# A change to a kernel

A Trainium2 kernel in Tile. Each change is traced through the code before it is run; then its result is given, and at the end why.

## The reference

~~~python
import numpy as np
def setup_inputs():
    batch, seq, dim = 32, 512, 1024
    return {
        "x": np.random.randn(batch, seq, dim).astype(np.float32),
        "eps": 1e-5,
    }
def reference(x: np.ndarray, eps: float) -> np.ndarray:
    mean = np.mean(x, axis=-1, keepdims=True)
    var = np.var(x, axis=-1, keepdims=True)
    return ((x - mean) / np.sqrt(var + eps)).astype(np.float32)
import numpy as _np_drawn
_drawn = setup_inputs
def setup_inputs():
    _np_drawn.random.seed(194170406)
    return _drawn()
~~~

## The kernel

This version passes the check below.

~~~python
from contextlib import ExitStack
import concourse.bass as bass
import concourse.tile as tile
from concourse import bass_utils, mybir
from concourse._compat import with_exitstack
@with_exitstack
def kernel_body(
    ctx: ExitStack,
    tc: tile.TileContext,
    x: bass.AP,
    eps: bass.AP,
    out: bass.AP,
):
    nc = tc.nc
    P = nc.NUM_PARTITIONS
    eps_val = float(eps) if not isinstance(eps, bass.AP) else 1e-5
    x2 = x.flatten_outer_dims()
    o2 = out.flatten_outer_dims()
    N, D = x2.shape
    BN_MAX = nc.vector.BN_STATS_FMAX
    assert D % BN_MAX == 0
    NSUB = D // BN_MAX
    K = 4
    rows_per_tile = P * K
    assert N % rows_per_tile == 0
    ntiles = N // rows_per_tile
    xin = ctx.enter_context(tc.tile_pool(name="xin", bufs=6))
    yout = ctx.enter_context(tc.tile_pool(name="yout", bufs=6))
    st = ctx.enter_context(tc.tile_pool(name="st", bufs=4))
    fdt = mybir.dt.float32
    AF = mybir.ActivationFunctionType
    ALU = mybir.AluOpType
    for t in range(ntiles):
        rows = slice(t * rows_per_tile, (t + 1) * rows_per_tile)
        xt = xin.tile([P, K, D], fdt)
        nc.sync.dma_start(out=xt, in_=x2[rows].rearrange("(p k) d -> p k d", p=P))
        stats = st.tile([P, K, NSUB, 6], fdt)
        mv = st.tile([P, K, 2], fdt)
        for k in range(K):
            for s in range(NSUB):
                nc.vector.bn_stats(
                    out=stats[:, k, s, :],
                    in_=xt[:, k, s * BN_MAX : (s + 1) * BN_MAX],
                )
            nc.vector.bn_aggr(out=mv[:, k, :], in_=stats[:, k, :, :])
        negmean = st.tile([P, K], fdt)
        nc.vector.tensor_scalar_mul(out=negmean, in0=mv[:, :, 0], scalar1=-1.0)
        vpe = st.tile([P, K], fdt)
        nc.vector.tensor_scalar(
            out=vpe, in0=mv[:, :, 1], scalar1=eps_val, scalar2=None, op0=ALU.add
        )
        ivar = st.tile([P, K], fdt)
        nc.vector.reciprocal(out=ivar, in_=vpe)
        rstd = st.tile([P, K], fdt)
        nc.scalar.activation(out=rstd, in_=ivar, func=AF.Sqrt, bias=0.0, scale=1.0)
        nmr = st.tile([P, K], fdt)
        nc.gpsimd.tensor_mul(out=nmr, in0=negmean, in1=rstd)
        yt = yout.tile([P, K, D], fdt)
        for k in range(K):
            nc.scalar.activation(
                out=yt[:, k, :],
                in_=xt[:, k, :],
                func=AF.Identity,
                bias=nmr[:, k : k + 1],
                scale=rstd[:, k : k + 1],
            )
        dst = o2[rows].rearrange("(p k) d -> p k d", p=P)
        nc.scalar.dma_start(out=dst, in_=yt)
_INS = ['x', 'eps']
_OUTS = [((32, 512, 1024), 'float32')]
_NUMBERS = {'eps': 1e-05}
def kernel(**inputs):
    import numpy as _np
    import concourse.bacc as _bacc
    import concourse.tile as _tile
    from concourse import mybir as _mybir
    from concourse.bass_utils import run_bass_kernel_spmd as _run
    nc = _bacc.Bacc("TRN2", target_bir_lowering=False, num_devices=1)
    arrays, args = {}, []
    for name in _INS:
        if name in _NUMBERS:
            args.append(_NUMBERS[name])
            continue
        a = _np.ascontiguousarray(inputs[name])
        if a.dtype.kind in "iu":
            a = a.astype(_np.int64)
        arrays[f"in_{name}_dram"] = a
        args.append(nc.dram_tensor(f"in_{name}_dram", a.shape, _mybir.dt.from_np(a.dtype), kind="ExternalInput").ap())
    for i, (shape, dtype) in enumerate(_OUTS):
        dt = _mybir.dt.from_np(_np.dtype(dtype))
        args.append(nc.dram_tensor(f"out_{i}_dram", shape, dt, kind="ExternalOutput").ap())
    with _tile.TileContext(nc) as tc:
        kernel_body(tc, *args)
    r = _run(nc, [arrays], core_ids=[0])
    got = tuple(r.results[0][f"out_{i}_dram"] for i in range(len(_OUTS)))
    return got[0]
~~~

## The check

Each version is built for the chip and then run in the instruction-level simulator with its race detector on. The run must end, and the outputs must be finite and agree with the reference within bounds. A version can fail by a data race, a semaphore race, a deadlock, NaN or inf, wrong values, a read of memory that it has not written, or a refusal by the build. The simulator fills memory that was never written with NaN and refuses most reads of bytes that still belong to an earlier tile. Tile gives a tile its slot at its first write; tiles of one tag take their slots in the order in which the code first writes them, while other ready work may be reordered; a deadlock over slots is found when the kernel is built. The race detector takes semaphore waits and drains, with what follows from them, as order. Queue order serves between TensorE's matmuls and transposes, except in the row-tile case below; on another engine it does not order a compute instruction's write after an earlier compute instruction's read, whatever the distance. It also counts as data races, when nothing orders them, two engines on one PSUM bank and 32-partition quadrant, reads included; two matmuls from different row tiles of one tiling mode into one bank and quadrant; and two Pool instructions in which different Q7 cores both read or both write the same 16 partitions, the cores being counted from each operand's start partition. A wait on an engine's compute instruction covers its earlier compute instructions. Most reads of SBUF or PSUM bytes last written under another tensor's name are refused, padding included.

## Change 1, to the kernel above

~~~diff
--- before.py
+++ after.py
@@ -3,6 +3,8 @@
 import concourse.tile as tile
 from concourse import bass_utils, mybir
 from concourse._compat import with_exitstack
+TILES = (4, 6, 10, 10, 10, 10, 10, 10, 10, 10, 10, 10, 10, 6, 2)
+SLOT, SLOTS = 10, 5
 @with_exitstack
 def kernel_body(
     ctx: ExitStack,
@@ -18,54 +20,147 @@
     o2 = out.flatten_outer_dims()
     N, D = x2.shape
     BN_MAX = nc.vector.BN_STATS_FMAX
-    assert D % BN_MAX == 0
     NSUB = D // BN_MAX
-    K = 4
-    rows_per_tile = P * K
-    assert N % rows_per_tile == 0
-    ntiles = N // rows_per_tile
-    xin = ctx.enter_context(tc.tile_pool(name="xin", bufs=6))
-    yout = ctx.enter_context(tc.tile_pool(name="yout", bufs=6))
-    st = ctx.enter_context(tc.tile_pool(name="st", bufs=4))
+    H = 2 * NSUB
+    assert sum(TILES) * P == N
     fdt = mybir.dt.float32
     AF = mybir.ActivationFunctionType
     ALU = mybir.AluOpType
-    for t in range(ntiles):
-        rows = slice(t * rows_per_tile, (t + 1) * rows_per_tile)
-        xt = xin.tile([P, K, D], fdt)
-        nc.sync.dma_start(out=xt, in_=x2[rows].rearrange("(p k) d -> p k d", p=P))
-        stats = st.tile([P, K, NSUB, 6], fdt)
-        mv = st.tile([P, K, 2], fdt)
+    def sbuf(name, shape):
+        return ctx.enter_context(nc.sbuf_tensor(name, shape, fdt))
+    plan, row, pos = [], 0, 0
+    for K in TILES:
+        at = pos % (SLOT * SLOTS)
+        plan.append((K, row, at, at // SLOT))
+        row += K
+        pos += K
+    ctx.enter_context(tc.tile_critical(no_gpsimd_drain=True))
+    ring = sbuf("ring", [P, SLOT * SLOTS, D])
+    stats = sbuf("stats", [P, SLOT * SLOTS, NSUB, 6])
+    half = sbuf("half", [P, SLOT, 2])
+    dev = sbuf("dev", [P, SLOT, H])
+    ss, nmean, std, rstd, nmr = (
+        sbuf(n, [P, 2, SLOT]) for n in ("ss", "nmean", "std", "rstd", "nmr")
+    )
+    eps_t = sbuf("eps_t", [P, 1])
+    ones = sbuf("ones", [P, SLOT])
+    sem = nc.alloc_semaphore
+    places = sorted({(at, K) for K, row, at, slot in plan})
+    landed = {p: sem(f"landed_{p[0]}_{p[1]}") for p in places}
+    stored = {p: sem(f"stored_{p[0]}_{p[1]}") for p in places}
+    taken, pool, act = sem("taken"), sem("pool"), sem("act")
+    def rows_of(a, row, K):
+        return a[row * P : (row + K) * P].rearrange("(p k) d -> p k d", p=P)
+    owner, wait = {}, []
+    count = {p: 0 for p in places}
+    for t, (K, row, at, slot) in enumerate(plan):
+        gone = sorted({owner[r] for r in range(at, at + K) if r in owner})
+        for g in gone:
+            p = plan[g][2], plan[g][0]
+            if g == gone[-1]:
+                break
+            nc.sync.wait_ge(stored[p], 16 * sum(1 for q in plan[: g + 1] if (q[2], q[0]) == p))
+        dma = nc.sync.dma_start(out=ring[:, at : at + K, :], in_=rows_of(x2, row, K))
+        if gone:
+            p = plan[gone[-1]][2], plan[gone[-1]][0]
+            n = sum(1 for q in plan[: gone[-1] + 1] if (q[2], q[0]) == p)
+            dma._wait_ge(stored[p], 16 * n)
+        dma.then_inc(landed[at, K], 16)
+        owner.update((r, t) for r in range(at, at + K))
+    def statistics(K, at):
         for k in range(K):
             for s in range(NSUB):
-                nc.vector.bn_stats(
-                    out=stats[:, k, s, :],
-                    in_=xt[:, k, s * BN_MAX : (s + 1) * BN_MAX],
+                i = nc.vector.bn_stats(
+                    out=stats[:, at + k, s, :],
+                    in_=ring[:, at + k, s * BN_MAX : (s + 1) * BN_MAX],
                 )
-            nc.vector.bn_aggr(out=mv[:, k, :], in_=stats[:, k, :, :])
-        negmean = st.tile([P, K], fdt)
-        nc.vector.tensor_scalar_mul(out=negmean, in0=mv[:, :, 0], scalar1=-1.0)
-        vpe = st.tile([P, K], fdt)
-        nc.vector.tensor_scalar(
-            out=vpe, in0=mv[:, :, 1], scalar1=eps_val, scalar2=None, op0=ALU.add
+                if k == 0 and s == 0:
+                    i._wait_ge(landed[at, K], 16)
+                if k == 0 and s == 1:
+                    i.then_inc(landed[at, K], -16)
+                if k == K - 1 and s == NSUB - 1:
+                    i.then_inc(taken, 1)
+    for K, row, at, slot in plan:
+        statistics(K, at)
+    npool, after_std, ready = 0, [], []
+    def gp(i, own=None, other=None):
+        nonlocal npool
+        if other is not None:
+            i._wait_ge(*other)
+        elif own:
+            i._wait_ge(pool, own)
+        i.then_inc(pool, 1)
+        npool += 1
+        return npool
+    g = nc.gpsimd
+    gp(g.memset(eps_t[:], eps_val))
+    gp(g.memset(ones[:], 1.0))
+    for t, (K, row, at, slot) in enumerate(plan):
+        b = t % 2
+        parts = stats[:, at : at + K].rearrange("p g s (h c) -> p g (s h) c", h=2)
+        mean4, m2 = parts[:, :, :, 1], parts[:, :, :, 2]
+        nm, d, h = nmean[:, b, :K], dev[:, :K], half[:, :K]
+        n = gp(
+            g.tensor_tensor(out=h, in0=mean4[:, :, 0:2], in1=mean4[:, :, 2:4], op=ALU.add),
+            other=(taken, t + 1),
         )
-        ivar = st.tile([P, K], fdt)
-        nc.vector.reciprocal(out=ivar, in_=vpe)
-        rstd = st.tile([P, K], fdt)
-        nc.scalar.activation(out=rstd, in_=ivar, func=AF.Sqrt, bias=0.0, scale=1.0)
-        nmr = st.tile([P, K], fdt)
-        nc.gpsimd.tensor_mul(out=nmr, in0=negmean, in1=rstd)
-        yt = yout.tile([P, K, D], fdt)
+        n = gp(g.tensor_tensor(out=nm, in0=h[:, :, 0], in1=h[:, :, 1], op=ALU.add), n)
+        n = gp(
+            g.tensor_scalar(out=nm, in0=nm, scalar1=-1.0 / H, scalar2=None, op0=ALU.mult), n
+        )
+        n = gp(
+            g.tensor_tensor(
+                out=d, in0=mean4, in1=nm.unsqueeze(2).to_broadcast([P, K, H]), op=ALU.add
+            ),
+            n,
+        )
+        n = gp(g.tensor_mul(out=d, in0=d, in1=d), n)
+        n = gp(
+            g.tensor_scalar(
+                out=d, in0=d, scalar1=float(D // H), scalar2=None, op0=ALU.mult
+            ),
+            n,
+        )
+        n = gp(g.tensor_tensor(out=d, in0=d, in1=m2, op=ALU.add), n)
+        n = gp(g.tensor_tensor(out=h, in0=d[:, :, 0:2], in1=d[:, :, 2:4], op=ALU.add), n)
+        n = gp(
+            g.tensor_tensor(out=ss[:, b, :K], in0=h[:, :, 0], in1=h[:, :, 1], op=ALU.add), n
+        )
+        after_std.append(n)
+        n = gp(
+            g.tensor_tensor(
+                out=rstd[:, b, :K], in0=ones[:, :K], in1=std[:, b, :K], op=ALU.divide
+            ),
+            other=(act, row + t + 1),
+        )
+        ready.append(
+            gp(g.tensor_mul(out=nmr[:, b, :K], in0=nm, in1=rstd[:, b, :K]), n)
+        )
+    for t, (K, row, at, slot) in enumerate(plan):
+        b = t % 2
+        nc.scalar.activation(
+            out=std[:, b, :K],
+            in_=ss[:, b, :K],
+            func=AF.Sqrt,
+            bias=eps_t[:],
+            scale=1.0 / D,
+        )._wait_ge(pool, after_std[t]).then_inc(act, 1)
         for k in range(K):
-            nc.scalar.activation(
-                out=yt[:, k, :],
-                in_=xt[:, k, :],
+            i = nc.scalar.activation(
+                out=ring[:, at + k, :],
+                in_=ring[:, at + k, :],
                 func=AF.Identity,
-                bias=nmr[:, k : k + 1],
-                scale=rstd[:, k : k + 1],
-            )
-        dst = o2[rows].rearrange("(p k) d -> p k d", p=P)
-        nc.scalar.dma_start(out=dst, in_=yt)
+                bias=nmr[:, b, k : k + 1],
+                scale=rstd[:, b, k : k + 1],
+            ).then_inc(act, 1)
+            if k == 0:
+                i._wait_ge(pool, ready[t])
+        nc.scalar.dma_start(
+            out=rows_of(o2, row, K), in_=ring[:, at : at + K, :]
+        )._wait_ge(act, row + K + t + 1).then_inc(stored[at, K], 16)
+    for p in places:
+        n = sum(1 for q in plan if (q[2], q[0]) == p)
+        nc.sync.wait_ge(stored[p], 16 * n)
 _INS = ['x', 'eps']
 _OUTS = [((32, 512, 1024), 'float32')]
 _NUMBERS = {'eps': 1e-05}
~~~

### Trace

1. The diff, hunk by hunk.
- Constants `TILES`, `SLOT, SLOTS = 10, 5`: variable tile sizes, a 50-row ring.
- The pools go. `ring`, `stats`, `half`, `dev`, `ss`, `nmean`, `std`, `rstd`, `nmr`, `eps_t`, `ones` become raw SBUF tensors inside `tile_critical`.
- Semaphores: `landed`/`stored` per place, plus `taken`, `pool`, `act`.
- Sync: loads with waits on `stored`. Vector: `bn_stats` only, with a `-16` on `landed`.
- GpSimd: combines the statistics, 11 ops per tile. Scalar: Sqrt, in-place Identity, stores. Sync: final waits.

2. Shapes. `TILES` is 4, 6, eleven 10s, 6, 2: the sum is 128, and 128·128 = 16384 = N. The `at` values are t0 0, t1 4, t2 10, t3 20, t4 30, t5 40, t6 0, t7 10, t8 20, t9 30, t10 40, t11 0, t12 10, t13 20, t14 26. No tile runs over row 50. There are nine places, hence 18+3 = 21 semaphores, against the 256 on the core, of which some are reserved.

3. Space. With `NSUB` = 2 (the four-part merge and `H` = 4 fit 512-wide chunks): ring 50·1024·4 = 204800, stats 50·12·4 = 2400, half 80, dev 160, five small tensors 5·80 = 400, eps_t 4, ones 40. The total is 207884 bytes. The Trainium skill's SBUF page gives about 208 KiB usable, so about 5,000 bytes remain; padding each of eleven tensors to 32 bytes adds under 200. It fits.

4. Does a load overwrite rows not yet stored? t6 covers 0..9, owners t0 and t1: `nc.sync.wait_ge` takes `stored[0,4]` at 16 and the DMA itself `stored[4,6]` at 16. t7 waits `stored[10,10]` ≥ 16, t12 ≥ 32. t13 has owner t8: `stored[20,10]` ≥ 32, t3 and t8 both counted. t14 at 26..27 still finds owner t8, because t13 took only 20..25. In each shared `stored`, the second store follows the second load, which waited for the first 16, so two stores never mix. Every reuse is covered.

5. Store counts. Scalar increments `act` 1+K times per tile. After t0 it is 5, and `row + K + t + 1` = 0+4+0+1 = 5. At t7, row 50: before the tile 57, after the Sqrt 58 = `row + t + 1`, after Identity 68 = 50+10+7+1. At t14: 126+2+15 = 143, the total. The store therefore waits for every Identity of its tile.

6. Pool counts. Two memsets, then 9 ops to `ss`, and 2 more: `after_std[0]` = 11, `ready[0]` = 13; t7 gives 88 and 90; the end is 167. All increments come from one engine. Each dependent op waits on the preceding count, so in-place `nm` and `d` read finished data.

7. Two ops have no own-count wait: the first `h` and the `rstd` divide. Does the first `h` at t overwrite `half` while t-1 still reads it for `ss`? The divide of t-1 stands in front and waits `act`, raised by the Sqrt, which waited `pool` ≥ `after_std[t-1]`, so the `ss` op is complete. The divide at t writes `rstd[b]`, read by Identity of t-2 and nmr of t-2: its `act` wait on the Sqrt of t covers earlier Scalar work, and the Pool waits of t-1 cover nmr. Both hold.

8. Other cross-engine reuse. `ss[b]` at t against the Sqrt of t-2: the divide of t-1 already waited for the Sqrt of t-1. `std[b]` written at t against the divide of t-2: `after_std[t]` covers it. `nmr` follows the divide. `eps_t` and `ones` are memset first, and later Pool counts cover them. All Pool operands start at partition 0 over 128 partitions, so each core stays on its own.

9. Vector against the rest. Identity overwrites ring rows that `bn_stats` reads: `ready[t]` follows `taken` ≥ t+1, incremented by the tile's last `bn_stats`. `stats` rows 0..9 are rewritten by t6 only after `landed[0,10]`, which follows the stores of t0 and t1, and so the Pool's reads. No pair is left unordered.

10. `landed` goes down: `i.then_inc(landed[at, K], -16)` on k=0, s=1, after the s=0 instruction waited for 16. Can the next load's 16 arrive first? For (10,10), t7's load waits `stored` of t2, hence `act`, `pool`, and `taken` from t2's last `bn_stats`, which covers the decrement. So the value goes 16, 0, 16.

11. Could t7's wait be met by t2's old 16, the decrement still pending? The waits between, on t3 to t6, do not reach t2's decrement by semaphore: t6's load needs only t0 and t1 stored. What stands between is Vector's own stream: 18 later `bn_stats` of t2 plus 80 of t3 to t6. The Trainium skill's PSUM page calls Vector's queue strict FIFO, and its ISA overview gives a queue depth of 8, so the decrementing instruction is far past when t7's wait is tried. How the detector treats an engine's own decrement against its later wait is not settled by these lines. This stays a residual doubt, not a demonstrated race.

12. Can the waits form a cycle? Loads t0 to t5 need nothing; Vector needs loads, Pool needs `taken`, Scalar needs Pool, stores need Scalar, t6 needs stores t0 and t1. Pool's divide needs the Sqrt, which needs only earlier Pool ops. Acyclic. Final waits are 16·n per place, matching the stores.

13. Values. Each chunk's six numbers are read as two triples with mean at 1 and squared deviations at 2; the Trainium skill does not say this layout, so the code's consistent use is taken. `(s h)` merges with step 3, four parts of 256. -mean is the sum times -1/4; `d` = 256·(mean_i − mean)² + M2; the sum over 1024 plus eps goes under Sqrt, then 1/std, then −mean·rstd as bias. This is the reference. Pool reads only SBUF, so its operands are legal in memory; for `ALU.divide` there the Trainium skill does not say.

14. Weighing: buffers, counts, space and arithmetic agree. The riskiest new access is the reuse of `landed` with `-16`, closed towards the next load by `dma._wait_ge(stored[p], 16 * n)` and towards the next wait by Vector's in-order stream. The smaller doubts are the negative increment and Pool divide at build. The forecast is a pass.

Verdict before the run: it passes the check (chance of passing: 69 in 100).

### Result

The version was refused by the build.

~~~text
AssertionError: tensor_tensor on nc.gpsimd: divide with in0 dt.float32, in1 dt.float32 and out dt.float32 has no Pool-engine datapath: with a floating-point out the Pool engine runs only pow, or add, subtract and mult on floating-point inputs (neuron-cc: NCC_IBIR766 "the Pool engine only supports pow/add/subtract/mult for float TensorTensor", or NCC_IXCG966 / NCC_IXCG083 when in0 is a 32- or 64-bit integer); use nc.vector.tensor_tensor
  line 188, in kernel: kernel_body(tc, *args)
  line 131, in kernel_body: g.tensor_tensor(
~~~

## Trying a fix

The message refuses a `tensor_tensor` on `nc.gpsimd` with `divide` and float32 in both inputs and the output. Line 131 is the inner frame, and the only such call is the one that writes `rstd[:, b, :K]` from `ones` and `std` with `op=ALU.divide`; the change added it. Steps 13 and 14 only doubted this operation. For a floating-point output the message allows `pow`, or add, subtract and mult. The other Pool `tensor_tensor` calls use add and `tensor_mul` is a multiply, so no second slip of this kind is printed. A repair has to supply 1/std. Raising `std` to the power -1 does so on Pool. The Vector operation that the message suggests would stand behind the in-order `bn_stats` stream and need new semaphore counts.

~~~diff
--- before.py
+++ after.py
@@ -95,5 +95,5 @@
     g = nc.gpsimd
     gp(g.memset(eps_t[:], eps_val))
-    gp(g.memset(ones[:], 1.0))
+    gp(g.memset(ones[:], -1.0))
     for t, (K, row, at, slot) in enumerate(plan):
         b = t % 2
@@ -130,5 +130,5 @@
         n = gp(
             g.tensor_tensor(
-                out=rstd[:, b, :K], in0=ones[:, :K], in1=std[:, b, :K], op=ALU.divide
+                out=rstd[:, b, :K], in0=std[:, b, :K], in1=ones[:, :K], op=ALU.pow
             ),
             other=(act, row + t + 1),
~~~

`ones` now holds the exponent -1.0 and has no other reader. `std` is positive, so the power is finite and equals the quotient to rounding. The instruction keeps its place, tensors, wait on `act` and increment of `pool`, so 11, 13 and 167 stand and space is unchanged. The `-16` was accepted when the Vector calls were traced, before line 131. The doubt left is how the race detector takes that decrement against a later wait on `landed`. Chance of passing: 69 in 100.

The patched version failed with a semaphore race.

~~~text
SemaphoreRace: DVE (I-193) waits for semaphore $103 landed_10_10 >= 16 but is not ordered after DVE (I-94) (decremented it to 0), which can make it false again: on hardware the wait may pass before that, after it, or never.
~~~

### A second try, on top of the first

The first fault is gone: the build took `pow`, and a fault that it hid shows, the doubt of step 11. The change's `i.then_inc(landed[at, K], -16)` sits on t2's second `bn_stats`. After it come 18 of t2 and 80 of t3 to t6, so t7's first is 99 later, as I-193 is after I-94. Queue order is no wait on that decrement, so t7's `>= 16` may meet t2's old 16. Places (0, 10), (20, 10), (30, 10) and (40, 10) recur likewise. One repair is one threshold per use. With the decrement gone, the count climbs and the n-th tile at a place waits for 16·n. The next load's increment is ordered behind the current wait through `taken`, `pool`, `act` and `stored`.

~~~diff
--- before.py
+++ after.py
@@ -68,5 +68,5 @@
         dma.then_inc(landed[at, K], 16)
         owner.update((r, t) for r in range(at, at + K))
-    def statistics(K, at):
+    def statistics(K, at, n):
         for k in range(K):
             for s in range(NSUB):
@@ -76,11 +76,9 @@
                 )
                 if k == 0 and s == 0:
-                    i._wait_ge(landed[at, K], 16)
-                if k == 0 and s == 1:
-                    i.then_inc(landed[at, K], -16)
+                    i._wait_ge(landed[at, K], 16 * n)
                 if k == K - 1 and s == NSUB - 1:
                     i.then_inc(taken, 1)
-    for K, row, at, slot in plan:
-        statistics(K, at)
+    for t, (K, row, at, slot) in enumerate(plan):
+        statistics(K, at, sum(1 for q in plan[: t + 1] if (q[2], q[0]) == (at, K)))
     npool, after_std, ready = 0, [], []
     def gp(i, own=None, other=None):
~~~

Place (10, 10) now counts 16, 32, 48 for t2, t7 and t12, and the other recurring places 16 and 32. Each wait needs every load issued so far at its place, so no old count satisfies it, and nothing makes it false again. `stored` already counts this way. No other semaphore goes down, and space is unchanged. What remains is a value error in the statistics or the power, or a data race not reported yet; both look unlikely. Chance of passing: 88 in 100.

The patched version passed the check.

The run confirms both patches together; the counting patch was not run without `pow`, and the patched version was not run on a chip. For the check it cures both faults: the reciprocal stays on Pool, and `landed` climbs so that each `bn_stats` wait asks for its own load. Only the count's return to zero is given up. The name `ones` now misleads, since it holds -1.0.

## Why change 1 failed

The rule for the first fault comes from the message: Pool has no float divide for `tensor_tensor`. Before the change the reciprocal ran on Vector, through `nc.vector.reciprocal`, so the rule did not bear on it. `ALU.pow` with an exponent of -1.0 gives the same value apart from rounding and keeps the work on Pool.

The second fault follows from the rule for a wait for at least a count: nothing that lowers the count and can make the wait false again may be unordered against that wait. The check takes waits and drains as that order, and the place of an instruction in Vector's queue is neither. Before the change Tile generated the semaphores, and the kernel had no decrement of its own.

A rising count answers this. An increment that the wait does not count is safe when it is ordered after the wait, and at each recurring place the next load's increment is.

On a chip. The build refuses this version, so no program exists and nothing reaches a chip.

The trace in hindsight. Step 13 reached the refused operation, `ALU.divide` on Pool, and left it open; step 14 called "Pool divide at build" a smaller doubt and forecast a pass. Legality in memory was checked, but not whether Pool has a float divide. The code gave a prompt to look harder: the divide is the only Pool `tensor_tensor` that does not add, and the earlier kernel took its reciprocal on Vector.

Step 11 found the right pair of instructions and saw that no semaphore reaches the decrement, yet ended in "a residual doubt, not a demonstrated race". The first patched run, no longer stopped at the build, reported it as a semaphore race. The stated check already counts waits and drains as order, and queue order only between TensorE instructions, so the lean on Vector's stream in step 14 was not enough. Step 10's ordering towards the next load holds, but the next wait was the one at risk. Step 9's "No pair is left unordered" therefore claimed too much: where a place recurs, the order of the tile's first `bn_stats` behind its load rests on that wait.

Step 11 also credits the queue depth of 8 to an ISA overview; the Trainium skill gives it on its TensorE and advanced-details pages.

Step 5's middle sample is wrong: row 50 belongs to t6, and t7 starts at row 60, so `act` stands at 67 before t7, 68 after its Sqrt and 78 after its Identity instructions. The formula `row + K + t + 1` and the total of 143 hold, as do 207884 bytes, 21 semaphores and 167 Pool instructions.

To carry over. When a change moves arithmetic to `nc.gpsimd`, check each operation against what Pool supports for that dtype, not only the operands' memory. By this message, a float `tensor_tensor` there may be pow, add, subtract or mult, and divide is refused. When a semaphore is reused, let its count rise with each use; a decrement on a compute instruction that can make the next wait false again needs an order before that wait that does not rest on the engine's queue.
